# A change to a kernel

A Trainium2 kernel in Tile. Each change is traced through the code before it is run; then its result is given, and at the end why.

## The inputs

From the reference program:

~~~python
D_MODEL = 2048
BATCH = 1
SEQ = 1024
DEPTH = 1
GMLP_CHUNK = 128
GMLP_GROUPS = 4
GMLP_GROUP_DIM = 128
GMLP_WIDTH = GMLP_GROUPS * GMLP_GROUP_DIM
DN_HEADS = 8
DN_HEAD_DIM = 128
DN_WIDTH = DN_HEADS * DN_HEAD_DIM
DN_CONV = 4
DN_CHUNK = 64
XA_HEADS = 4
XA_HEAD_DIM = 128
XA_WIDTH = XA_HEADS * XA_HEAD_DIM
N_MEM = 256
MIX_WIDTH = GMLP_WIDTH + DN_WIDTH + XA_WIDTH
EPS = 1e-6
SEG_WIDTHS = (GMLP_WIDTH, GMLP_WIDTH, GMLP_WIDTH,
              DN_WIDTH, DN_WIDTH, DN_WIDTH, DN_WIDTH, DN_HEADS, DN_HEADS,
              XA_WIDTH, XA_WIDTH)
IN_WIDTH = sum(SEG_WIDTHS)
SPLIT_POINTS = tuple(sum(SEG_WIDTHS[:i + 1]) for i in range(len(SEG_WIDTHS) - 1))
kernel_name = "hybrid_gmlp_gated_deltanet_memxattn_block"
_drawn_inputs = setup_inputs
def setup_inputs(seed: int = 0) -> dict:
    key = jax.random.key(seed)
    ks = jax.random.split(key, 16)
    f32 = jnp.float32
    nrm = lambda k_, shp: jax.random.normal(k_, shp, f32)
    x = nrm(ks[0], (BATCH, SEQ, D_MODEL))
    mem = nrm(ks[1], (BATCH, N_MEM, D_MODEL))
    ln_g = 1.0 + 0.1 * nrm(ks[2], (DEPTH, D_MODEL))
    w_in = nrm(ks[3], (DEPTH, D_MODEL, IN_WIDTH)) * D_MODEL ** -0.5
    gmlp_ln_g = 1.0 + 0.1 * nrm(ks[4], (DEPTH, GMLP_WIDTH))
    gmlp_ln_b = 0.1 * nrm(ks[5], (DEPTH, GMLP_WIDTH))
    gmlp_ws = nrm(ks[6], (DEPTH, GMLP_GROUPS, GMLP_CHUNK, GMLP_CHUNK)) * GMLP_CHUNK ** -0.5
    gmlp_bs = 1.0 + 0.1 * nrm(ks[7], (DEPTH, GMLP_GROUPS, GMLP_CHUNK))
    conv_w = nrm(ks[8], (DEPTH, DN_CONV, 3 * DN_WIDTH)) * DN_CONV ** -0.5
    dn_a_log = jnp.log(jax.random.uniform(ks[9], (DEPTH, DN_HEADS), f32, minval=1.0, maxval=16.0))
    dt = jnp.exp(jax.random.uniform(ks[10], (DEPTH, DN_HEADS), f32,
                                    minval=math.log(1e-3), maxval=math.log(1e-1)))
    dn_dt_bias = dt + jnp.log(-jnp.expm1(-dt))
    dn_norm_g = 1.0 + 0.1 * nrm(ks[11], (DEPTH, DN_HEAD_DIM))
    mem_norm_g = 1.0 + 0.1 * nrm(ks[12], (DEPTH, D_MODEL))
    w_mem_kv = nrm(ks[13], (DEPTH, D_MODEL, 2 * XA_WIDTH)) * D_MODEL ** -0.5
    w_out = nrm(ks[14], (DEPTH, MIX_WIDTH, D_MODEL)) * MIX_WIDTH ** -0.5
    final_g = 1.0 + 0.1 * nrm(ks[15], (D_MODEL,))
    return {"x": x, "mem": mem, "ln_g": ln_g, "w_in": w_in,
            "gmlp_ln_g": gmlp_ln_g, "gmlp_ln_b": gmlp_ln_b, "gmlp_ws": gmlp_ws, "gmlp_bs": gmlp_bs,
            "conv_w": conv_w, "dn_a_log": dn_a_log, "dn_dt_bias": dn_dt_bias, "dn_norm_g": dn_norm_g,
            "mem_norm_g": mem_norm_g, "w_mem_kv": w_mem_kv, "w_out": w_out, "final_g": final_g}
def setup_inputs(seed=0):
    import zlib
    import numpy as np
    out = dict(_drawn_inputs(seed))
    spreads = {}
    factors = {'gmlp_ln_g': 4.471,
     'gmlp_ln_b': 4.129,
     'gmlp_bs': 3.209,
     'mem_norm_g': 8.0,
     'dn_norm_g': 3.029}
    for name, (base, spread) in spreads.items():
        noise = np.random.default_rng([zlib.crc32(name.encode()), seed]).standard_normal(out[name].shape)
        drawn = base * np.exp(spread * noise) if base else spread * noise
        out[name] = __import__('jax').numpy.asarray(drawn.astype(out[name].dtype))
    for name, factor in factors.items():
        out[name] = (out[name] * factor).astype(out[name].dtype)
    return out
~~~

## The kernel

This version passes the check below.

~~~python
import math
from contextlib import ExitStack
import concourse.bass as bass
import concourse.tile as tile
from concourse import mybir
from concourse.masks import make_identity
from concourse._compat import with_exitstack
F32 = mybir.dt.float32
F32R = mybir.dt.float32r
AF = mybir.ActivationFunctionType
ALU = mybir.AluOpType
AX = mybir.AxisListType
PSUM = bass.MemoryType.PSUM
DRAM = bass.MemoryType.DRAM
P = 128
D = 2048
KT = D // P
NQ = 4
SEQ = 1024
HT = 512
NT = HT // P
NMEM = 256
GW, DW, XW = 512, 1024, 512
NG, NH, NX = 4, 8, 4
EPS = 1e-6
C_U, C_V, C_Z = 0, GW, 2 * GW
C_Q = 3 * GW
C_K = C_Q + DW
C_DV = C_K + DW
C_DZ = C_DV + DW
C_AB = C_DZ + DW
C_CQ = C_AB + 2 * NH
C_CZ = C_CQ + XW
KP = 4
NEG = -1.0e30
GELU_C = math.sqrt(2.0 / math.pi)
@with_exitstack
def kernel_body(
    ctx: ExitStack,
    tc: tile.TileContext,
    x: bass.AP,
    mem: bass.AP,
    ln_g: bass.AP,
    w_in: bass.AP,
    gmlp_ln_g: bass.AP,
    gmlp_ln_b: bass.AP,
    gmlp_ws: bass.AP,
    gmlp_bs: bass.AP,
    conv_w: bass.AP,
    dn_a_log: bass.AP,
    dn_dt_bias: bass.AP,
    dn_norm_g: bass.AP,
    mem_norm_g: bass.AP,
    w_mem_kv: bass.AP,
    w_out: bass.AP,
    final_g: bass.AP,
    out: bass.AP,
):
    nc = tc.nc
    x, mem, w_in, out = x[0], mem[0], w_in[0], out[0]
    w_mem_kv, w_out, conv_w = w_mem_kv[0], w_out[0], conv_w[0]
    cst = ctx.enter_context(tc.tile_pool(name="cst", bufs=1))
    act = ctx.enter_context(tc.tile_pool(name="act", bufs=1))
    wp = ctx.enter_context(tc.tile_pool(name="wp", bufs=1))
    dr = ctx.enter_context(tc.tile_pool(name="dr", bufs=1, space=DRAM))
    uid = [0]
    def T(pool, shape, tag, bufs, dt=F32):
        uid[0] += 1
        return pool.tile(list(shape), dt, name=f"{tag}_{uid[0]}", tag=tag, bufs=bufs)
    def C(shape, name):
        return cst.tile(list(shape), F32, name=name, tag=name)
    def bc(ap, n):
        return ap.unsqueeze(ap.ndim).to_broadcast(list(ap.shape) + [n])
    def rep(ap, n):
        return ap.unsqueeze(1).to_broadcast([ap.shape[0], n, ap.shape[1]])
    V, S, G, PE = nc.vector, nc.scalar, nc.gpsimd, nc.tensor
    pp = ctx.enter_context(tc.tile_pool(name="pp", bufs=1))
    ps = ctx.enter_context(tc.tile_pool(name="ps", bufs=1, space=PSUM))
    def acc():
        return T(ps, [P, HT], "acc", 2)
    def tpb():
        return T(ps, [P, HT], "tp", 2)
    def dnb():
        return T(ps, [P, HT], "dn", 4)
    def load_rows(src, tag):
        xh = [T(pp, [P, 2, HT], tag, 2) for _ in range(2)]
        for c2 in range(2):
            nc.sync.dma_start(
                xh[c2], src[:, c2 * 2 * HT : (c2 + 1) * 2 * HT].rearrange("p (c n) -> p c n", n=HT)
            )
        return xh
    mem_rows = [load_rows(mem[0:P], "inv")]
    rows = C([P, P], "rows")
    nc.sync.dma_start(rows[0:96], conv_w.rearrange("k (c p) -> (k c) p", p=P))
    nc.sync.dma_start(rows[96:112], ln_g[0].rearrange("(c p) -> c p", p=P))
    nc.sync.dma_start(rows[112:128], mem_norm_g[0].rearrange("(c p) -> c p", p=P))
    mem_rows.append(load_rows(mem[P : 2 * P], "gt2"))
    ident = C([P, P], "ident")
    make_identity(nc, ident)
    ones = C([P, P], "ones")
    G.memset(ones, 1.0)
    utri = C([P, P], "utri")
    G.affine_select(out=utri, in_=ones, compare_op=ALU.is_ge, fill=0.0, base=0,
                    pattern=[[1, P]], channel_multiplier=-1)
    mneg = C([P, P], "mneg")
    G.memset(mneg, 0.0)
    G.affine_select(out=mneg, in_=mneg, compare_op=ALU.is_ge, fill=NEG, base=0,
                    pattern=[[1, P]], channel_multiplier=-1)
    mhalf = C([P, 32], "mhalf")
    G.memset(mhalf, -0.5)
    def rsqrt_to(o, a):
        G.tensor_tensor(out=o, in0=a, in1=mhalf[:, : a.shape[1]], op=ALU.pow)
    rows2 = C([9, P], "rows2")
    nc.sync.dma_start(rows2[0:4], gmlp_ln_g[0].rearrange("(c p) -> c p", p=P))
    nc.sync.dma_start(rows2[4:8], gmlp_ln_b[0].rearrange("(c p) -> c p", p=P))
    nc.sync.dma_start(rows2[8:9], dn_norm_g)
    dtb = C([P, NH], "dtb")
    nc.sync.dma_start(dtb, dn_dt_bias[0].partition_broadcast(P))
    nal = C([P, NH], "nal")
    nc.sync.dma_start(nal, dn_a_log[0].partition_broadcast(P))
    S.activation(nal, nal, AF.Exp)
    V.tensor_scalar(nal, nal, -1.0, None, op0=ALU.mult)
    pt = tpb()
    PE.transpose(pt[:, 0:P], rows, ident)
    PE.transpose(pt[:, P : P + 9], rows2, ident[0:9, 0:9])
    cw = C([P, 96], "cw")
    V.tensor_scalar(cw, pt[:, 0:96], 0.5, None, op0=ALU.mult)
    gcol = C([P, 32], "gcol")
    V.tensor_copy(gcol, pt[:, 96:128])
    col2 = C([P, 9], "col2")
    V.tensor_scalar(col2[:, 0:8], pt[:, P : P + 8], 0.25, None, op0=ALU.mult)
    V.tensor_scalar(col2[:, 8:9], pt[:, P + 8 : P + 9], 0.5, None, op0=ALU.mult)
    abf = T(pp, [P, KT, 16], "E", 2)
    nc.sync.dma_start(abf, w_in[:, C_AB : C_AB + 16].rearrange("(k p) c -> p k c", p=P))
    abw = cst.tile([P, KT * 32 + 96], F32R, name="abw", tag="abw")
    V.tensor_scalar(abw[:, KT * 32 :], ident[:, 0:96], 0.0, None, op0=ALU.mult)
    abv = abw[:, 0 : KT * 32].rearrange("p (k c) -> p k c", c=32)
    S.copy(abv[:, :, 0:16], abf)
    V.tensor_tensor(out=abv[:, :, 16:32], in0=abf, in1=abv[:, :, 0:16], op=ALU.subtract)
    halo = C([P, 24, 3], "halo")
    V.memset(halo, 0.0)
    st = [C([P, P], f"st{h}") for h in range(NH)]
    for h in range(NH):
        V.memset(st[h], 0.0)
    mix_d = [dr.tile([KT, P, HT], F32, name=f"mixd{h}", tag=f"mixd{h}") for h in range(2)]
    hT_d = dr.tile([KT, P, HT], F32, name="hTd", tag="hTd")
    later = []
    def split_to(hi, lo, src, eng=None):
        S.copy(hi, src)
        (eng or G).tensor_tensor(out=lo, in0=src, in1=hi, op=ALU.subtract)
    def w_piece(src, eng=None, rawtag=None):
        raw = T(pp, src.shape, *rawtag) if rawtag else T(wp, src.shape, "wraw", 4)
        nc.sync.dma_start(raw, src)
        hi = T(wp, src.shape, "whi", 5, F32R)
        lo = T(wp, src.shape, "wlo", 5, F32R)
        split_to(hi, lo, raw, eng)
        return hi, lo
    def proj(w, c0, rhs, engs=(None,)):
        n = rhs(0)[0].shape[-1]
        a = acc()
        todo = later[:]
        later.clear()
        for kp in range(KT // KP):
            hi, lo = w_piece(
                w[kp * KP * P : (kp + 1) * KP * P, c0 : c0 + P].rearrange("(k p) c -> p k c", p=P),
                engs[kp % len(engs)],
            )
            for kk in range(KP):
                k = kp * KP + kk
                rh, rl = rhs(k)
                PE.matmul(a[:, :n], hi[:, kk], rh, start=k == 0, stop=False)
                PE.matmul(a[:, :n], hi[:, kk], rl, start=False, stop=False)
                PE.matmul(a[:, :n], lo[:, kk], rh, start=False, stop=k == KT - 1)
        for fn in todo:
            fn()
        return a
    def flush():
        while later:
            later.pop(0)()
    def norm_rows(xh):
        xt = [xh[c // 2][:, c % 2] for c in range(4)]
        ss = T(pp, [P, 4], "ss", 4)
        for c in range(4):
            jk = T(pp, [P, HT], "jk", 1)
            S.activation(jk, xt[c], AF.Square, accum_out=ss[:, c : c + 1])
        r = T(pp, [P, 2], "rr", 4)
        V.tensor_reduce(r[:, 0:1], ss, axis=AX.X, op=ALU.add)
        V.tensor_scalar(r[:, 0:1], r[:, 0:1], 1.0 / D, EPS, op0=ALU.mult, op1=ALU.add)
        rsqrt_to(r[:, 1:2], r[:, 0:1])
        for c in range(4):
            V.tensor_scalar(xt[c], xt[c], r[:, 1:2], None, op0=ALU.mult)
        return xt
    def spread(xt, g0, put):
        for q in range(NQ):
            tp = tpb()
            for k in range(4):
                PE.transpose(tp[:, k * P : (k + 1) * P], xt[q][:, k * P : (k + 1) * P], ident)
            hg = T(pp, [P, 4, P], "tn", 3)
            V.tensor_tensor(
                out=hg, in0=tp.rearrange("p (k t) -> p k t", t=P),
                in1=bc(gcol[:, g0 + 4 * q : g0 + 4 * q + 4], P), op=ALU.mult,
            )
            put(q, hg)
    def act_quads(n=HT):
        his = [T(act, [P, 4, HT], "ahi", 4, F32R) for _ in range(NQ)]
        los = [T(act, [P, 4, HT], "alo", 4, F32R) for _ in range(NQ)]
        return his, los
    mhi, mlo = [], []
    for i in range(KT // 2):
        mhi.append(T(pp, [P, 2, NMEM], ("kT", "qT")[i % 2], 4, F32R))
        mlo.append(T(pp, [P, 2, NMEM], ("vs", "kd")[i % 2], 4, F32R))
    def mrhs(k):
        return mhi[k // 2][:, k % 2], mlo[k // 2][:, k % 2]
    for mt in range(2):
        xt = norm_rows(mem_rows[mt])
        def put_mem(q, hg, mt=mt):
            for k in range(2):
                sl = slice(mt * P, (mt + 1) * P)
                split_to(mhi[2 * q + k][:, :, sl], mlo[2 * q + k][:, :, sl], hg[:, 2 * k : 2 * k + 2], (V, G)[k])
        spread(xt, 16, put_mem)
    his0, los0 = act_quads()
    def prep0(tt):
        xt = norm_rows(load_rows(x[tt * P : (tt + 1) * P], ("ut2", "inv", "gt2", "ut2")[tt]))
        def put(q, hg):
            sl = slice(tt * P, (tt + 1) * P)
            split_to(his0[q][:, :, sl], los0[q][:, :, sl], hg, (V, G)[q % 2])
        spread(xt, 0, put)
    kv_d = dr.tile([2, NX, P, 2, NMEM], F32, name="kvd", tag="kvd")
    for h in range(NX):
        a = proj(w_mem_kv, h * P, mrhs, (None, V))
        t = T(pp, [P, 2, NMEM], "zg", 4, F32R)
        split_to(t[:, 0], t[:, 1], a[:, :NMEM], V)
        nc.sync.dma_start(kv_d[0, h], t.bitcast(F32))
        if h % 2 == 0:
            prep0(h // 2)
    for h in range(NX):
        a = proj(w_mem_kv, XW + h * P, mrhs, (None, V))
        vt = T(pp, [P, NMEM], "E", 2)
        S.copy(vt, a[:, :NMEM])
        def turn(h=h, vt=vt):
            tp = dnb()
            for mt in range(2):
                PE.transpose(tp[:, mt * P : (mt + 1) * P], vt[:, mt * P : (mt + 1) * P], ident)
            t = T(pp, [P, 2, NMEM], "zg", 4, F32R)
            split_to(t[:, 0], t[:, 1], tp[:, :NMEM], V)
            nc.sync.dma_start(kv_d[1, h], t.bitcast(F32))
        later.append(turn)
        if h % 2 == 0:
            prep0(2 + h // 2)
    wsT = [C([P, P], f"wsT{g}") for g in range(NG)]
    bt = [C([P, P], f"bt{g}") for g in range(NG)]
    def gmlp_consts():
        bsb = T(pp, [P, NG * P], "E", 2)
        nc.sync.dma_start(bsb, gmlp_bs[0].rearrange("g t -> (g t)").partition_broadcast(P))
        V.tensor_scalar(bsb, bsb, 0.25, None, op0=ALU.mult)
        wt = T(pp, [P, NG, P], "E", 2)
        nc.sync.dma_start(wt, gmlp_ws[0].rearrange("g t s -> t g s"))
        tp = dnb()
        for g in range(NG):
            PE.transpose(tp[:, g * P : (g + 1) * P], wt[:, g], ident)
        for g in range(NG):
            V.tensor_tensor(out=wsT[g], in0=tp[:, g * P : (g + 1) * P], in1=utri, op=ALU.mult)
        tp = dnb()
        for g in range(NG):
            sl = slice(g * P, (g + 1) * P)
            PE.matmul(tp[:, sl], ones, wsT[g], start=True, stop=True)
            V.scalar_tensor_tensor(bt[g], tp[:, sl], col2[:, 4 + g : 5 + g], bsb[:, sl], op0=ALU.mult, op1=ALU.add)
    later.append(gmlp_consts)
    def prep1(tt):
        xt = norm_rows(load_rows(x[HT + tt * P : HT + (tt + 1) * P], ("inv", "gt2")[tt % 2]))
        def put(q, hg):
            nc.sync.dma_start(
                hT_d[4 * q : 4 * q + 4, :, tt * P : (tt + 1) * P].rearrange("k p n -> p k n"), hg
            )
        spread(xt, 0, put)
    RTAGS = (
        (("kT", 4, 1), ("qT", 4, 1)) * 2
        + (("E", 2, 1), ("E", 2, 1), ("gt2", 2, 2), ("E", 2, 1), ("E", 2, 1), ("inv", 2, 2), ("inv", 2, 2), ("gt2", 2, 2)),
        (("gt2", 2, 2), ("inv", 2, 2), ("ut2", 2, 2), ("gt2", 2, 2), ("inv", 2, 2), ("ut2", 2, 2)) * 2,
    )
    def reload(src, tags):
        his, los = act_quads()
        k, i = 0, 0
        while k < KT:
            tag, bufs, n = tags[i]
            raw = T(pp, [P, n, HT], tag, bufs)
            nc.sync.dma_start(raw, src[k : k + n].rearrange("k p n -> p k n"))
            for kk in range(n):
                split_to(his[k // 4][:, k % 4], los[k // 4][:, k % 4], raw[:, kk], (V, G)[k % 2])
                k += 1
            i += 1
        return his, los
    def half(hf, his, los):
        def rhs(k):
            return his[k // 4][:, k % 4], los[k // 4][:, k % 4]
        def project(c0):
            return proj(w_in, c0, rhs)
        def store_mix(k, t):
            nc.sync.dma_start(mix_d[hf][k], t)
        def tanh_gate(a, o):
            t = T(pp, [P, HT], "tn", 3)
            S.activation(t, a, AF.Tanh, scale=0.5)
            V.scalar_tensor_tensor(o, t, 1.0, a, op0=ALU.add, op1=ALU.mult)
        def to_tokens(src):
            tp = tpb()
            for tt in range(NT):
                PE.transpose(tp[:, tt * P : (tt + 1) * P], src[:, tt * P : (tt + 1) * P], ident)
            return tp.rearrange("p (t c) -> p t c", c=P)
        def gelu2(a, o):
            S.copy(o, a)
            t = T(pp, [P, HT], "tn", 3)
            S.activation(t, o, AF.Square)
            V.tensor_scalar(t, t, 0.044715 * GELU_C, GELU_C, op0=ALU.mult, op1=ALU.add)
            V.tensor_tensor(out=t, in0=t, in1=o, op=ALU.mult)
            S.activation(t, t, AF.Tanh)
            V.scalar_tensor_tensor(o, t, 1.0, o, op0=ALU.add, op1=ALU.mult)
        vk = [T(pp, [P, GW], tag, 4) for tag in ("ai", "ai", "kd", "kd")]
        for g in range(NG):
            a = project(C_V + g * P)
            gv = T(pp, [P, HT], "vs", 4)
            gelu2(a, gv)
            def turn(g=g, gv=gv):
                tp = to_tokens(gv)
                for tt in range(NT):
                    S.copy(vk[tt][:, g * P : (g + 1) * P], tp[:, tt])
            later.append(turn)
            if hf == 0:
                later.append(lambda g=g: prep1(g))
        def layer_norm():
            for tt in range(NT):
                bst = T(pp, [P, 6], "bst", 2)
                V.bn_stats(bst, vk[tt])
                mvr = T(pp, [P, 3], "mvr", 2)
                V.bn_aggr(mvr[:, 0:2], bst)
                V.tensor_scalar(mvr[:, 1:2], mvr[:, 1:2], 4.0 * EPS, None, op0=ALU.add)
                rsqrt_to(mvr[:, 2:3], mvr[:, 1:2])
                V.tensor_scalar(vk[tt], vk[tt], mvr[:, 0:1], mvr[:, 2:3], op0=ALU.subtract, op1=ALU.mult)
        later.append(layer_norm)
        for g in range(NG):
            u = T(pp, [P, HT], "qT", 4)
            gelu2(project(C_U + g * P), u)
            z = T(pp, [P, HT], "kT", 4)
            tanh_gate(project(C_Z + g * P), z)
            V.tensor_tensor(out=z, in0=z, in1=u, op=ALU.mult)
            def gate(g=g, u=u, z=z):
                d = tpb()
                for tt in range(NT):
                    PE.matmul(d[:, tt * P : (tt + 1) * P], vk[tt][:, g * P : (g + 1) * P], wsT[g],
                              start=True, stop=True)
                V.scalar_tensor_tensor(u.rearrange("p (t c) -> p t c", c=P), d.rearrange("p (t c) -> p t c", c=P),
                                       col2[:, g : g + 1], rep(bt[g], NT), op0=ALU.mult, op1=ALU.add)
                V.tensor_tensor(out=u, in0=u, in1=z, op=ALU.mult)
                store_mix(g, u)
            later.append(gate)
        sm = 1.0 / math.sqrt(P)
        mkT, mv = [], []
        for i in range(NX // 2):
            for j, (tag, to) in enumerate((("gt2", mkT), ("ut2", mv))):
                t = T(pp, [P, 2, 2, NMEM], tag, 2, F32R)
                nc.gpsimd.dma_start(t, kv_d[j, 2 * i : 2 * i + 2].rearrange("h p s m -> p h s m"))
                to += [t[:, 0], t[:, 1]]
        for h in range(NX):
            cq = [T(pp, [P, HT], "kT", 4, F32R) for _ in range(2)]
            split_to(*cq, project(C_CQ + h * P), V)
            pT = [[T(pp, [P, HT], tag, 4, F32R) for tag in ("vs", "kd")] for _ in range(2)]
            def scores(h=h, cq=cq, pT=pT):
                for t2 in range(2):
                    d = tpb()
                    for j in range(2):
                        tt = 2 * t2 + j
                        sl = slice(tt * P, (tt + 1) * P)
                        dj = d[:, j * NMEM : (j + 1) * NMEM]
                        PE.matmul(dj, cq[0][:, sl], mkT[h][:, 0], start=True, stop=False)
                        PE.matmul(dj, cq[0][:, sl], mkT[h][:, 1], start=False, stop=False)
                        PE.matmul(dj, cq[1][:, sl], mkT[h][:, 0], start=False, stop=True)
                    dv = d.rearrange("p (j m) -> p j m", m=NMEM)
                    mx = T(pp, [P, 4], "mx", 4)
                    V.tensor_reduce(mx[:, 0:2], dv, axis=AX.X, op=ALU.max)
                    V.tensor_scalar(mx[:, 0:2], mx[:, 0:2], -sm, None, op0=ALU.mult)
                    pr = T(pp, [P, 2, NMEM], "E", 2)
                    for j in range(2):
                        S.activation(pr[:, j], dv[:, j], AF.Exp, bias=mx[:, j : j + 1], scale=sm,
                                     accum_out=mx[:, 2 + j : 3 + j])
                    V.reciprocal(mx[:, 2:4], mx[:, 2:4])
                    V.tensor_tensor(out=pr, in0=pr, in1=bc(mx[:, 2:4], NMEM), op=ALU.mult)
                    tp = tpb()
                    for m in range(2):
                        for j in range(2):
                            PE.transpose(tp[:, (2 * m + j) * P : (2 * m + j + 1) * P],
                                         pr[:, j, m * P : (m + 1) * P], ident)
                    for m in range(2):
                        sl = slice(t2 * 2 * P, (t2 + 1) * 2 * P)
                        split_to(pT[m][0][:, sl], pT[m][1][:, sl], tp[:, 2 * m * P : (2 * m + 2) * P], V)
            later.append(scores)
            z = T(pp, [P, HT], "qT", 4)
            tanh_gate(project(C_CZ + h * P), z)
            def mixin(h=h, pT=pT, z=z):
                d = tpb()
                for m in range(2):
                    PE.matmul(d, mv[h][:, 0, m * P : (m + 1) * P], pT[m][0], start=m == 0, stop=False)
                    PE.matmul(d, mv[h][:, 0, m * P : (m + 1) * P], pT[m][1], start=False, stop=False)
                    PE.matmul(d, mv[h][:, 1, m * P : (m + 1) * P], pT[m][0], start=False, stop=m == 1)
                V.scalar_tensor_tensor(z, d, 0.5, z, op0=ALU.mult, op1=ALU.mult)
                store_mix(NG + NH + h, z)
            later.append(mixin)
        NU = NT * NH
        a = acc()
        for k in range(KT):
            rh, rl = rhs(k)
            wk = abw[:, k * 32 : k * 32 + P]
            PE.matmul(a, wk, rh, start=k == 0, stop=False)
            PE.matmul(a, wk, rl, start=False, stop=k == KT - 1)
        ab = T(pp, [32, HT], "tn", 3)
        S.copy(ab, a[0:32])
        sc = T(pp, [P, 12, NT, NH], "sc", 1)
        beta, gg, gc, egl, edk, ngb = (sc[:, i] for i in range(6))
        w0, w1, w2, w3, w4, egc = (sc[:, i] for i in range(6, 12))
        gc_d = dr.tile([NT, NH, P], F32, name=f"gcd{hf}", tag=f"gcd{hf}")
        def decays():
            tp = tpb()
            for tt in range(NT):
                PE.transpose(tp[:, tt * 32 : tt * 32 + 32], ab[:, tt * P : (tt + 1) * P], ident[0:32, 0:32])
            abt = T(pp, [P, NT, 2 * NH], "abt", 1)
            tpv = tp[:, 0 : NT * 32].rearrange("p (t c) -> p t c", c=32)
            S.copy(abt, tpv[:, :, 0 : 2 * NH])
            V.tensor_tensor(out=abt, in0=abt, in1=tpv[:, :, 2 * NH :], op=ALU.add)
            S.activation(beta, abt[:, :, NH:], AF.Tanh, scale=0.5)
            V.tensor_scalar(beta, beta, 1.0, 0.5, op0=ALU.add, op1=ALU.mult)
            V.tensor_tensor(out=w0, in0=abt[:, :, 0:NH], in1=rep(dtb, NT), op=ALU.add)
            S.activation(w1, w0, AF.Abs)
            S.activation(w1, w1, AF.Exp, scale=-1.0)
            V.tensor_scalar(w2, w1, 2.0, None, op0=ALU.add)
            V.reciprocal(w2, w2)
            V.tensor_tensor(out=w2, in0=w1, in1=w2, op=ALU.mult)
            V.tensor_tensor(out=w3, in0=w2, in1=w2, op=ALU.mult)
            V.tensor_scalar(w4, w3, 1.0 / 15.0, None, op0=ALU.mult)
            for c in (13.0, 11.0, 9.0, 7.0, 5.0, 3.0):
                V.scalar_tensor_tensor(w4, w4, 1.0 / c, w3, op0=ALU.add, op1=ALU.mult)
            V.scalar_tensor_tensor(w4, w4, 1.0, w2, op0=ALU.add, op1=ALU.mult)
            V.tensor_scalar(w0, w0, 0.0, None, op0=ALU.max)
            V.scalar_tensor_tensor(w0, w4, 2.0, w0, op0=ALU.mult, op1=ALU.add)
            V.tensor_tensor(out=gg, in0=w0, in1=rep(nal, NT), op=ALU.mult)
            dp = dnb()
            ggf = gg.rearrange("p t h -> p (t h)")
            PE.matmul(dp[:, 0:NU], utri, ggf, start=True, stop=True)
            PE.matmul(dp[:, NU : 2 * NU], ones, ggf, start=True, stop=True)
            gcf = gc.rearrange("p t h -> p (t h)")
            V.tensor_copy(gcf, dp[:, 0:NU])
            S.activation(egl.rearrange("p t h -> p (t h)"), dp[:, NU : 2 * NU], AF.Exp)
            V.tensor_tensor(out=edk.rearrange("p t h -> p (t h)"), in0=dp[:, NU : 2 * NU], in1=gcf, op=ALU.subtract)
            S.activation(edk, edk, AF.Exp)
            S.activation(egc, gc, AF.Exp)
            V.tensor_scalar(ngb, egc, -1.0, None, op0=ALU.mult)
            tp = tpb()
            PE.transpose(tp[0:NU, 0:P], gcf, ident)
            gr = T(pp, [NU, P], "gr", 1)
            V.tensor_copy(gr, tp[0:NU, 0:P])
            nc.sync.dma_start(gc_d.rearrange("t h p -> (t h) p"), gr)
        later.append(decays)
        def conv(which, h, o):
            ct = which * NH + h
            a = project((C_Q, C_K, C_DV)[which] + h * P)
            xr = T(pp, [P, HT + 3], "xr", 2)
            V.tensor_copy(xr[:, 0:3], halo[:, ct])
            S.copy(xr[:, 3:], a)
            V.tensor_copy(halo[:, ct], xr[:, HT : HT + 3])
            w = [cw[:, k * 24 + ct : k * 24 + ct + 1] for k in range(4)]
            V.tensor_scalar(o, xr[:, 0:HT], w[0], None, op0=ALU.mult)
            for k in range(1, 4):
                V.scalar_tensor_tensor(o, xr[:, k : k + HT], w[k], o, op0=ALU.mult, op1=ALU.add)
            t = T(pp, [P, HT], "tn", 3)
            S.activation(t, o, AF.Tanh)
            V.scalar_tensor_tensor(o, t, 1.0, o, op0=ALU.add, op1=ALU.mult)
        def sumsq(o, src):
            for tt in range(NT):
                jk = T(pp, [P, P], "jq", 1)
                S.activation(jk, src[:, tt], AF.Square, accum_out=o[:, tt : tt + 1])
        def qk(h, q, k, hs, gt):
            qt = to_tokens(q)
            sumsq(hs[:, 0], qt)
            kt = to_tokens(k)
            sumsq(hs[:, 1], kt)
            kd = T(pp, [P, NT, P], "kd", 4)
            V.tensor_tensor(out=kd, in0=kt, in1=bc(edk[:, :, h], P), op=ALU.mult)
            V.tensor_scalar(hs[:, 0:2], hs[:, 0:2], EPS, None, op0=ALU.add)
            V.reciprocal(hs[:, 3], hs[:, 1])
            V.tensor_tensor(out=hs[:, 3], in0=hs[:, 3], in1=beta[:, :, h], op=ALU.mult)
            V.tensor_scalar(hs[:, 2], hs[:, 3], -1.0, None, op0=ALU.mult)
            rsqrt_to(hs[:, 4], hs[:, 1])
            V.tensor_tensor(out=hs[:, 4], in0=hs[:, 4], in1=hs[:, 1], op=ALU.mult)
            e = T(pp, [P, NT, P], "E", 2)
            nc.sync.dma_start(e, gc_d[:, h].partition_broadcast(P))
            eg = T(pp, [P, NT, P], "tn", 3)
            S.activation(eg, e, AF.Exp)
            for tt in range(NT):
                V.scalar_tensor_tensor(e[:, tt], e[:, tt], gc[:, tt, h : h + 1], mneg,
                                       op0=ALU.subtract, op1=ALU.min)
            S.activation(e, e, AF.Exp)
            ch = T(pp, [P, NT, 2, P], "inv", 2, F32R)
            cl = T(pp, [P, NT, 2, P], "inv", 2, F32R)
            for i, src in enumerate((k, q)):
                split_to(ch[:, :, i], cl[:, :, i], src.rearrange("p (t c) -> p t c", c=P))
            ai = T(pp, [P, NT, P], "ai", 4)
            for t2 in range(NT // 2):
                d = dnb()
                for j in range(2):
                    tt = 2 * t2 + j
                    dd = d[:, j * 2 * P : (j + 1) * 2 * P]
                    PE.matmul(dd, ch[:, tt, 0], ch[:, tt], start=True, stop=False)
                    PE.matmul(dd, ch[:, tt, 0], cl[:, tt], start=False, stop=False)
                    PE.matmul(dd, cl[:, tt, 0], ch[:, tt], start=False, stop=True)
                dv = d.rearrange("p (t s c) -> p t s c", s=2, c=P)
                for j in range(2):
                    tt = 2 * t2 + j
                    V.scalar_tensor_tensor(gt[:, tt], dv[:, j, 0], hs[:, 2, tt : tt + 1], e[:, tt],
                                           op0=ALU.mult, op1=ALU.mult)
                ts = slice(2 * t2, 2 * t2 + 2)
                V.tensor_tensor(out=ai[:, ts], in0=dv[:, :, 1], in1=e[:, ts], op=ALU.mult)
            V.tensor_tensor(out=q, in0=q, in1=eg.rearrange("p t c -> p (t c)"), op=ALU.mult)
            return kd, ai
        def inverse(gt):
            gd = T(pp, [32, 32, 32], "inv", 2)
            gv = gt.rearrange("p h t i -> p (h t) i")
            gdr = T(dr, [32, 32, 32], "gdr", 2)
            for b in range(4):
                sl = slice(b * 32, (b + 1) * 32)
                nc.sync.dma_start(gdr[b * 8 : (b + 1) * 8].rearrange("c j i -> j c i"), gv[sl, :, sl])
            nc.sync.dma_start(gd, gdr)
            ti = T(pp, [32, 32, 32], "inv", 2)
            tmp = T(pp, [32, 256], "tn", 3)
            G.memset(ti, 0.0)
            G.affine_select(out=ti, in_=ti, compare_op=ALU.not_equal, fill=1.0, base=0,
                            pattern=[[1, 32], [-1, 32]], channel_multiplier=0)
            for j in range(31):
                n, m = 31 - j, j + 1
                tv = tmp[:, 0 : n * m].rearrange("p (n m) -> p n m", m=m)
                V.tensor_tensor(out=tv, in0=bc(gd[:, j, j + 1 :], m), in1=rep(ti[:, j, 0:m], n), op=ALU.mult)
                V.tensor_tensor(out=ti[:, j + 1 :, 0:m], in0=ti[:, j + 1 :, 0:m], in1=tv, op=ALU.add)
            V.tensor_copy(gd.rearrange("p i m -> p m i"), ti)
            tdr = T(dr, [32, 32, 32], "tdr", 2)
            nc.sync.dma_start(tdr, ti)
            udr = T(dr, [32, 32, 32], "udr", 2)
            nc.sync.dma_start(udr, gd)
            return tdr, udr
        def levels(gt, tdr, udr):
            NB = 2 * NT
            g = gt.rearrange("p h t i -> p (h t) i")
            t = T(pp, [P, NB, 64], "tT", 1)
            ut = T(pp, [P, 2, NT, P], "ut2", 2)
            u = ut.rearrange("p h t i -> p (h t) i")
            G.memset(t[0:64], 0.0)
            G.memset(u, 0.0)
            for b in range(4):
                sl = slice(b * 32, (b + 1) * 32)
                if b < 3:
                    c0 = 32 * (b % 2)
                    nc.sync.dma_start(t[sl, :, c0 : c0 + 32], tdr[b * 8 : (b + 1) * 8].rearrange("c i j -> i c j"))
                nc.sync.dma_start(u[sl, :, sl], udr[b * 8 : (b + 1) * 8].rearrange("c i j -> i c j"))
            y = T(pp, [P, NB, 32], "yT", 1)
            d = dnb()
            d32 = d[:, 0 : NB * 32].rearrange("p (c m) -> p c m", m=32)
            for c in range(NB):
                for b in (0, 64):
                    PE.matmul(d32[b + 32 : b + 64, c], g[b : b + 32, c, b + 32 : b + 64], t[b : b + 32, c, 0:32],
                              start=True, stop=True)
            for b in (0, 64):
                S.copy(y[b + 32 : b + 64], d32[b + 32 : b + 64])
            du = dnb()
            d32 = du[:, 0 : NB * 32].rearrange("p (c m) -> p c m", m=32)
            for c in range(NB):
                for b in (0, 64):
                    PE.matmul(d32[b : b + 32, c], y[b + 32 : b + 64, c], u[b + 32 : b + 64, c, b + 32 : b + 64],
                              start=True, stop=True)
                PE.matmul(d32[32:64, c], u[32:64, c, 32:64], y[32:64, c], start=True, stop=True)
            for b in (0, 64):
                V.tensor_copy(u[b : b + 32, :, b + 32 : b + 64], d32[b : b + 32])
            S.copy(t[32:64, :, 0:32], d32[32:64])
            y2 = T(pp, [P, NB, 64], "y2", 1)
            d = dnb()
            d64 = d.rearrange("p (c m) -> p c m", m=64)
            for c in range(NB):
                PE.matmul(d64[64:P, c], g[0:64, c, 64:P], t[0:64, c], start=True, stop=True)
            S.copy(y2[64:P], d64[64:P])
            d = dnb()
            d64 = d.rearrange("p (c m) -> p c m", m=64)
            for c in range(NB):
                PE.matmul(d64[0:64, c], y2[64:P, c], u[64:P, c, 64:P], start=True, stop=True)
            V.tensor_copy(u[0:64, :, 64:P], d64[0:64])
            return ut
        def v_rows(v, hs):
            vs = T(pp, [P, NT, P], "vs", 4)
            V.tensor_tensor(out=vs, in0=to_tokens(v), in1=bc(hs[:, 4], P), op=ALU.mult)
            return vs
        def scan(h, q, k, kd, hs, ai, u, vs):
            s = st[h]
            for tt in range(NT):
                sl = slice(tt * P, (tt + 1) * P)
                d = dnb()
                PE.matmul(d[:, 0:P], k[:, sl], s, start=True, stop=True)
                r3 = T(pp, [P, P], "r3", 2)
                V.scalar_tensor_tensor(r3, d[:, 0:P], ngb[:, tt, h : h + 1], vs[:, tt],
                                       op0=ALU.mult, op1=ALU.add)
                d = dnb()
                PE.matmul(d[:, 0:P], u[:, tt], r3, start=True, stop=True)
                w = T(pp, [P, P], "ww", 2)
                S.activation(w, d[:, 0:P], AF.Copy, scale=hs[:, 3, tt : tt + 1])
                d = dnb()
                PE.matmul(d[:, 0:P], q[:, sl], s, start=True, stop=False)
                PE.matmul(d[:, 0:P], ai[:, tt], w, start=False, stop=True)
                S.copy(vs[:, tt], d[:, 0:P])
                d2 = dnb()
                PE.matmul(d2[:, 0:P], kd[:, tt], w, start=True, stop=True)
                V.scalar_tensor_tensor(s, s, egl[:, tt, h : h + 1], d2[:, 0:P], op0=ALU.mult, op1=ALU.add)
        def heads_out(h, hs, ob, z):
            sumsq(hs[:, 5], ob)
            V.reciprocal(hs[:, 6], hs[:, 0])
            V.tensor_scalar(hs[:, 6], hs[:, 6], 1.0 / P, None, op0=ALU.mult)
            V.tensor_tensor(out=hs[:, 7], in0=hs[:, 6], in1=hs[:, 5], op=ALU.mult)
            V.tensor_scalar(hs[:, 7], hs[:, 7], 1.0 / P, EPS, op0=ALU.mult, op1=ALU.add)
            V.tensor_scalar(hs[:, 8], hs[:, 0], float(P), None, op0=ALU.mult)
            V.tensor_tensor(out=hs[:, 8], in0=hs[:, 7], in1=hs[:, 8], op=ALU.mult)
            rsqrt_to(hs[:, 9], hs[:, 8])
            V.tensor_tensor(out=ob, in0=ob, in1=bc(hs[:, 9], P), op=ALU.mult)
            tp = dnb()
            for tt in range(NT):
                PE.transpose(tp[:, tt * P : (tt + 1) * P], ob[:, tt], ident)
            V.scalar_tensor_tensor(z, tp, col2[:, 8:9], z, op0=ALU.mult, op1=ALU.mult)
            store_mix(NG + h, z)
        for p in range(NH // 2):
            hp = (2 * p, 2 * p + 1)
            gt = T(pp, [P, 2, NT, P], "gt2", 2)
            qs, ks, hss, rest = [], [], [], []
            vss = [None, None]
            for i, h in enumerate(hp):
                q = T(pp, [P, HT], "qT", 4)
                conv(0, h, q)
                k = T(pp, [P, HT], "kT", 4)
                conv(1, h, k)
                hs = T(pp, [P, 10, NT], "hs", 4)
                qs.append(q)
                ks.append(k)
                hss.append(hs)
                later.append(lambda h=h, q=q, k=k, hs=hs, i=i: rest.append(qk(h, q, k, hs, gt[:, i])))
            for i, h in enumerate(hp):
                v = T(pp, [P, HT], "tn", 3)
                conv(2, h, v)
                def v_later(i=i, v=v):
                    vss[i] = v_rows(v, hss[i])
                later.append(v_later)
            inv = inverse(gt)
            def gate(i):
                z = T(pp, [P, HT], "zg", 4)
                tanh_gate(project(C_DZ + hp[i] * P), z)
                return z
            zs = [gate(0)]
            ut = levels(gt, *inv)
            for i, h in enumerate(hp):
                kd, ai = rest[i]
                scan(h, qs[i], ks[i], kd, hss[i], ai, ut[:, i], vss[i])
            zs.append(gate(1))
            for i, h in enumerate(hp):
                fn = lambda h=h, hs=hss[i], ob=vss[i], z=zs[i]: heads_out(h, hs, ob, z)
                later.append(lambda fn=fn: later.append(fn))
        flush()
    half(0, his0, los0)
    half(1, *reload(hT_d, RTAGS[0]))
    fg = [T(pp, [P, HT], "ai", 4) for _ in range(4)]
    for c in range(4):
        nc.sync.dma_start(fg[c], final_g[c * HT : (c + 1) * HT].partition_broadcast(P))
    for hf in range(2):
        his, los = reload(mix_d[hf], RTAGS[hf])
        ys = [[None] * 4 for _ in range(NT)]
        ssy = [T(pp, [P, 4], "ssy", 8) for _ in range(NT)]
        def finish(tt, hf=hf, ys=ys, ssy=ssy):
            r = T(pp, [P, 2], "ry", 4)
            V.tensor_reduce(r[:, 0:1], ssy[tt], axis=AX.X, op=ALU.add)
            V.tensor_scalar(r[:, 0:1], r[:, 0:1], 1.0 / D, EPS, op0=ALU.mult, op1=ALU.add)
            rsqrt_to(r[:, 1:2], r[:, 0:1])
            r0 = hf * HT + tt * P
            for c in range(4):
                y = ys[tt][c]
                if c % 2:
                    S.activation(y, y, AF.Copy, scale=r[:, 1:2])
                else:
                    V.tensor_scalar(y, y, r[:, 1:2], None, op0=ALU.mult)
                nc.sync.dma_start(out[r0 : r0 + P, c * HT : (c + 1) * HT], y)
        for c in range(4):
            cs = slice(c * HT, (c + 1) * HT)
            first, last = hf == 0 and c == 0, hf == 1 and c == 3
            for tts in ((0, 1), (2, 3)) if first or last else ((0, 1, 2, 3),):
                if first or last:
                    aa = [acc() for _ in tts]
                elif (hf * 4 + c) % 2:
                    aa = [tpb(), tpb(), acc(), acc()]
                else:
                    aa = [dnb() for _ in tts]
                def product(i, tt, k, hi, lo):
                    sl = slice(tt * P, (tt + 1) * P)
                    mh, ml = his[k // 4][:, k % 4, sl], los[k // 4][:, k % 4, sl]
                    PE.matmul(aa[i], mh, hi, start=k == 0, stop=False)
                    PE.matmul(aa[i], mh, lo, start=False, stop=False)
                    PE.matmul(aa[i], ml, hi, start=False, stop=k == KT - 1)
                held = []
                for k in range(KT):
                    w = w_piece(w_out[k * P : (k + 1) * P, cs], (G, V)[k % 2], ("tn", 3) if k % 2 else None)
                    if later and k % 3 == 2:
                        later.pop(0)()
                    if last and k >= KT - 4:
                        held.append((k, *w))
                    else:
                        for i, tt in enumerate(tts):
                            product(i, tt, k, *w)
                for i, tt in enumerate(tts):
                    for w in held:
                        product(i, tt, *w)
                for i, tt in enumerate(tts):
                    y = T(pp, [P, HT], (("kT", "qT"), ("vs", "kd"))[c % 2][tt // 2], 4)
                    xr = T(pp, [P, HT], "E", 2)
                    r0 = hf * HT + tt * P
                    nc.sync.dma_start(xr, x[r0 : r0 + P, cs])
                    V.tensor_tensor(out=y, in0=aa[i], in1=xr, op=ALU.add)
                    jk = T(pp, [P, HT], "jk", 1)
                    S.activation(jk, y, AF.Square, accum_out=ssy[tt][:, c : c + 1])
                    (V if last else G).tensor_tensor(out=y, in0=y, in1=fg[c], op=ALU.mult)
                    ys[tt][c] = y
                    if last:
                        finish(tt)
                    elif c == 3:
                        later.append(lambda tt=tt, finish=finish: finish(tt))
_INS = ['x', 'mem', 'ln_g', 'w_in', 'gmlp_ln_g', 'gmlp_ln_b', 'gmlp_ws', 'gmlp_bs', 'conv_w', 'dn_a_log',
        'dn_dt_bias', 'dn_norm_g', 'mem_norm_g', 'w_mem_kv', 'w_out', 'final_g']
_OUTS = [((1, 1024, 2048), 'float32')]
def kernel(**inputs):
    import numpy as _np
    import concourse.bacc as _bacc
    import concourse.tile as _tile
    from concourse import mybir as _mybir
    from concourse.bass_utils import run_bass_kernel_spmd as _run
    nc = _bacc.Bacc("TRN2", target_bir_lowering=False, num_devices=1)
    arrays, args = {}, []
    for name in _INS:
        a = _np.ascontiguousarray(inputs[name])
        arrays[f"in_{name}_dram"] = a
        args.append(nc.dram_tensor(f"in_{name}_dram", a.shape, _mybir.dt.from_np(a.dtype), kind="ExternalInput").ap())
    for i, (shape, dtype) in enumerate(_OUTS):
        dt = _mybir.dt.from_np(_np.dtype(dtype))
        args.append(nc.dram_tensor(f"out_{i}_dram", shape, dt, kind="ExternalOutput").ap())
    with _tile.TileContext(nc) as tc:
        kernel_body(tc, *args)
    r = _run(nc, [arrays], core_ids=[0])
    got = tuple(r.results[0][f"out_{i}_dram"] for i in range(len(_OUTS)))
    return got[0]
~~~

## The check

Each version is built for the chip and then run in the instruction-level simulator with its race detector on. The run must end, and the outputs must be finite and agree with the reference within bounds. A version can fail by a data race, a semaphore race, a deadlock, NaN or inf, wrong values, a read of memory that it has not written, or a refusal by the build. The simulator fills memory that was never written with NaN and refuses most reads of bytes that still belong to an earlier tile. Tile gives a tile its slot at its first write; tiles of one tag take their slots in the order in which the code first writes them, while other ready work may be reordered; a deadlock over slots is found when the kernel is built. The race detector takes semaphore waits and drains, with what follows from them, as order. Queue order serves between TensorE's matmuls and transposes, except in the row-tile case below; on another engine it does not order a compute instruction's write after an earlier compute instruction's read, whatever the distance. It also counts as data races, when nothing orders them, two engines on one PSUM bank and 32-partition quadrant, reads included; two matmuls from different row tiles of one tiling mode into one bank and quadrant; and two Pool instructions in which different Q7 cores both read or both write the same 16 partitions, the cores being counted from each operand's start partition. A wait on an engine's compute instruction covers its earlier compute instructions. Most reads of SBUF or PSUM bytes last written under another tensor's name are refused, padding included.

## Change 1, to the kernel above

~~~diff
--- before.py
+++ after.py
@@ -315,17 +315,17 @@
             S.activation(t, t, AF.Tanh)
             V.scalar_tensor_tensor(o, t, 1.0, o, op0=ALU.add, op1=ALU.mult)
         vk = [T(pp, [P, GW], tag, 4) for tag in ("ai", "ai", "kd", "kd")]
-        for g in range(NG):
-            a = project(C_V + g * P)
-            gv = T(pp, [P, HT], "vs", 4)
-            gelu2(a, gv)
-            def turn(g=g, gv=gv):
-                tp = to_tokens(gv)
-                for tt in range(NT):
-                    S.copy(vk[tt][:, g * P : (g + 1) * P], tp[:, tt])
-            later.append(turn)
-            if hf == 0:
-                later.append(lambda g=g: prep1(g))
+        aa = [tpb(), tpb(), acc(), acc()]
+        for k in range(KT):
+            hi, lo = w_piece(w_in[k * P : (k + 1) * P, C_V : C_V + GW])
+            rh, rl = rhs(k)
+            for tt in range(NT):
+                sl = slice(tt * P, (tt + 1) * P)
+                PE.matmul(aa[tt], rh[:, sl], hi, start=k == 0, stop=False)
+                PE.matmul(aa[tt], rh[:, sl], lo, start=False, stop=False)
+                PE.matmul(aa[tt], rl[:, sl], hi, start=False, stop=k == KT - 1)
+        for tt in (2, 3, 0, 1):
+            gelu2(aa[tt], vk[tt])
         def layer_norm():
             for tt in range(NT):
                 bst = T(pp, [P, 6], "bst", 2)
@@ -352,6 +352,8 @@
                 V.tensor_tensor(out=u, in0=u, in1=z, op=ALU.mult)
                 store_mix(g, u)
             later.append(gate)
+            if hf == 0:
+                later.append(lambda g=g: prep1(g))
         sm = 1.0 / math.sqrt(P)
         mkT, mv = [], []
         for i in range(NX // 2):
~~~

### Trace

**Step 1. The diff, hunk by hunk.**
- Hunk 1 removes the four `project(C_V + g * P)` calls, the `gv` tiles (tag `vs`), the `turn` closures and the four `prep1(g)` entries in `later`. It adds `aa = [tpb(), tpb(), acc(), acc()]`, which takes both `tp` and both `acc` banks. A 16-trip k loop follows, with `[128, 512]` weight pieces and 12 matmuls per trip. Then `gelu2(aa[tt], vk[tt])` runs in the order 2, 3, 0, 1.
- Hunk 2 appends `prep1(g)` after `gate` in the u/z loop, for `hf == 0`. It touches tags `inv`, `gt2`, `jk`, `ss`, `rr`, `tp`, `tn` and DRAM `hT_d`.

**Step 2. Is the new product the same matrix?** `PE.matmul(aa[tt], rh[:, sl], hi, ...)` has stationary `[128 k, 128 tokens]` and moving `[128 k, 512]`. The output is `[128 tokens, 512]` fp32, 2 KiB, exactly one bank. By the Trainium skill's TensorE page a matmul gives `lhsT.T @ rhs`, so `aa[tt][t, c]` sums `h[k, t] * w[k, C_V + c]`. The three terms high·high, high·low and low·high are the old ones with roles swapped. At k = 0 only the first has `start=True`; at k = 15 the last has `stop=True`. Each group has its own bank, so no start flag clears another group's bits. The layout is token-major, which is what `vk[tt][:, g * P : (g + 1) * P]` held after `turn`. Values agree.

**Step 3. Weight pieces.** `raw = T(wp, src.shape, "wraw", 4)` is now `[128, 512]` rather than `[128, 4, 128]`: 2 KiB per partition either way. `whi` and `wlo` have 5 slots. At k = 0 the pieces take the next slots, at k = 7 they reuse slots whose twelve matmuls are complete, and k = 15 is alike. No read of a later piece is needed to free an earlier one, so this loop closes.

**Step 4. Do the four accumulators block each other or the pending work?** Entering `half(0)`, `later` holds `turn(h=3)` from the kv loop and `gmlp_consts`. The new loop never calls `proj`, so neither is emitted inside it. Earlier `tp` tiles end with the read in `spread`, and earlier `acc` tiles with `S.copy(vt, a[:, :NMEM])`. All four banks become free. `gelu2` begins with `S.copy(o, a)`, the only PSUM read, so each bank is released there. `project(C_U)` then takes `acc` slots freed by tt = 2 and 3. No cycle here.

**Step 5. Is `vk` written before its readers, and the constants too?** `gelu2` fills all 512 columns of every `vk[tt]`. `later` at `project(C_U + 0)` is `turn(h=3)`, `gmlp_consts`, `layer_norm`, in that order, so `wsT` and `bt` are written there. `gate(0)` is appended after `project(C_Z + 0)` and emitted in `project(C_U + 1)`, after all of these. The `kd` slots for `vk[2]` and `vk[3]` come from `mlo`, whose last reader is the last `w_mem_kv` projection. This holds.

**Step 6. Where does each `prep1(g)` now run?** Entries are emitted by the next `proj`, through `for fn in todo: fn()`:
- g = 0: appended after `gate(0)`, emitted in `project(C_U + 128)`; tag `inv`.
- g = 1: emitted in `project(C_U + 256)`; tag `gt2`.
- g = 2: emitted in `project(C_U + 384)`; tag `inv`.
- g = 3: there is no further u/z trip, so it is emitted in the next `proj` anywhere, which is `project(C_CQ + 0)` in the cross-attention loop; tag `("inv", "gt2")[1]`, thus `gt2`.

Between the u/z loop and that call the code runs `for j, (tag, to) in enumerate((("gt2", mkT), ("ut2", mv)))` with `nc.gpsimd.dma_start(t, kv_d[...])`. So two `gt2` tiles for `mkT` are first written in code order before `prep1(3)`.

**Step 7. Can `prep1(3)` get its slots?** `gt2` has 2 slots. Order of first writes: `prep1(1)` halves (both slots), `mkT` pair 0, `mkT` pair 1, then `prep1(3)` halves `xh[0]` and `xh[1]`. `prep1(1)` finishes and lets the `mkT` pairs in. Pair 0 is read by `PE.matmul(dj, cq[0][:, sl], mkT[h][:, 0], ...)` in `scores(0)` and `scores(1)`; pair 1 in `scores(2)` and `scores(3)`. So `xh[0]` must wait for the end of `scores(1)`, and `xh[1]` for the end of `scores(3)`.

**Step 8. Could the scheduler run the scores first and so escape?** `scores(0)` is appended after `project(C_CQ + 0)` and emitted in `project(C_CZ + 0)`, behind `prep1(3)` in code order. Its first line `d = tpb()` takes tag `tp`. `prep1(3)` reaches `spread`, whose `tp = tpb()` tiles, four of them, are first written by `PE.transpose(tp[...], xt[q]...)`. Tiles of one tag are first written in code order, so `d` of `scores(0)` comes after those four. The transposes read `xt`, which needs `xh`, which needs the `gt2` slots. The chain is:
- `scores(0)` waits for the `tp` tiles of `prep1(3)`;
- those wait for the rows in `gt2`;
- the `gt2` slots wait for `scores(1)` and `scores(3)`.

That is a closed cycle, on every schedule. Tag `tn` adds a second one: the four `hg` tiles of `prep1(3)` precede the `t` of `tanh_gate` for `C_CZ`, whose `z` sits beyond.

In the version before, `prep1(3)` was emitted in `project(C_U + 0)`, ahead of the `mkT` writes; this move removed that order.

**Step 9. Remaining places.** For `hf == 1` no `prep1` is appended, and `flush()` leaves `later` empty. `hT_d` would be read only by `reload` after `half(0)`, later than all four entries. New matmul operands are F32R in SBUF with full 128 partitions, and the outputs are fp32 in PSUM. `gelu2` runs on ScalarE and VectorE, which the Trainium skill's PSUM page lets read PSUM. No operand rule is broken.

**Step 10. Weighing.** The new projection itself stands. The fault is the shift of `prep1(3)` past the `mkT` loads, which hold both `gt2` slots until scores that are queued behind `prep1(3)` in tag `tp`. It does not depend on timing, and slot deadlocks are found when the kernel is built, before any value or race could appear. The forecast is a deadlock.

Verdict before the run: it deadlocks (chance of passing: 4 in 100).

### Result

The version deadlocked.

~~~text
DeadlockException: Deadlock detected!
Tile xr_753_3685 (needed by I-3686, InstTensorCopy from kernel.py::466) is waiting for a slot of tag 'xr' of pool 'pp' (bufs=2); all of that tag's slots are held by xr_702_3443, xr_718_3528.
Tile tT_1088_5343 (needed by I-5345, InstMemset from kernel.py::553) is waiting for a slot of tag 'tT' of pool 'pp' (bufs=1); all of that tag's slots are held by tT_847_4194.
Tile ut2_848_4195 (needed by I-4197, InstMemset from kernel.py::554) is waiting for a slot of tag 'ut2' of pool 'pp' (bufs=2); all of that tag's slots are held by ut2_487_2362, ut2_489_2366.
Tile gt2_506_2451 (needed by I-2453, InstDMACopy from kernel.py::88) is waiting for a slot of tag 'gt2' of pool 'pp' (bufs=2); all of that tag's slots are held by gt2_486_2360, gt2_488_2364.
Tile acc_594_2852 (needed by I-2859, InstMatmult from kernel.py::171) is waiting for a slot of tag 'acc' of pool 'ps' (bufs=2); all of that tag's slots are held by acc_527_2511, acc_570_2726.
Tile whi_618_2962 (needed by I-2964, InstTensorCopy from kernel.py::149) is waiting for a slot of tag 'whi' of pool 'wp' (bufs=5); all of that tag's slots are held by whi_596_2855, whi_599_2873, whi_602_2891, whi_605_2909, whi_615_2944.
Tile wraw_641_3086 (needed by I-3087, InstDMACopy from kernel.py::153) is waiting for a slot of tag 'wraw' of pool 'wp' (bufs=4); all of that tag's slots are held by wraw_617_2960, wraw_620_2978, wraw_623_2996, wraw_638_3068.
If the tiles on a line above must be live at the same time, raise bufs= for their tag or give some of them another tag.
  line 750, in kernel: with _tile.TileContext(nc) as tc:
~~~

## Trying a fix

Steps 7 and 8 found this fault: `gt2_506_2451`, needed by the InstDMACopy at line 88 in `load_rows`, is `prep1(3)`; holders `gt2_486_2360` and `gt2_488_2364` are the `mkT` pairs. The append after `gate` set it off; `prep1(3)` must precede those loads.

~~~diff
--- before.py
+++ after.py
@@ -340,4 +340,6 @@
             u = T(pp, [P, HT], "qT", 4)
             gelu2(project(C_U + g * P), u)
+            if hf == 0:
+                later.append(lambda g=g: prep1(g))
             z = T(pp, [P, HT], "kT", 4)
             tanh_gate(project(C_Z + g * P), z)
@@ -353,6 +355,4 @@
                 store_mix(g, u)
             later.append(gate)
-            if hf == 0:
-                later.append(lambda g=g: prep1(g))
         sm = 1.0 / math.sqrt(P)
         mkT, mv = [], []
~~~

Each `prep1(g)` is now emitted in `project(C_Z + g * P)`, so the fourth comes before the `mkT` writes and before `scores(0)` takes `tp`. Its rows in `gt2` depend only on finished work. The new risk is tag `tn`: four `hg` tiles precede the `t` of `tanh_gate`, but each ends with its DMA into `hT_d`. No tile is added. A fault hidden in the token-major projection remains possible but unlikely. Chance of passing: 92 in 100.

The patched version passed the check.

The pass confirms that emitting the fourth `prep1` before the `mkT` loads ends the deadlock; the simulator and its race detector found nothing behind it, though the patched version was not run on a chip. For the check the patch cures the fault. It gives up no part of the token-major projection, only the place of `prep1` after `gate`. Appending all four entries after `later.append(layer_norm)` would also put them ahead of those loads.

## Why change 1 failed

The rule that decides the case is the one stated with the check: Tile gives a tile its slot at its first write, and tiles of one tag are first written in the order of the code. The place where a deferred closure is emitted therefore fixes its turn in every tag that it uses.

Before the change, `prep1(3)` was emitted in `project(C_U + 0)`. It stood ahead of the `mkT` loads in `gt2` and ahead of `scores(0)` in `tp`, so neither could block it.

On a chip. The build stops while the instructions are being ordered, so no program exists and nothing reaches a chip.

The trace in hindsight. The forecast of a deadlock was right. Steps 6 to 8 decided it. The message settles the holders of `gt2`; the link over `tp` rests on the code. The "second one" over `tn` in step 8 was left unfinished. It closes through `acc`: the `C_CZ` products of h = 0 and 1 hold both banks while `tanh_gate` waits for a `tn` tile behind the `hg` tiles, and the `C_CQ` products of h = 2 and 3, which the last `scores` need, wait for those banks. The patched version has neither cycle. It keeps the new projection, which supports steps 2 to 5 in the simulator.

To carry over. When a deferred closure is appended later in a loop, find which call emits its last entry, and check whether tiles written in between hold its slots until work that is queued behind it in another shared tag.
